# Second-layer FFN: far down-products added to x two rows per DMA, with ScalarE and VectorE steps reordered in the first and last paired blocks

A Trainium2 kernel in raw Bass, reviewed for correctness before it was run.

## The reference

~~~python
import math
import jax, jax.numpy as jnp
from jax import lax
import numpy as np
D_MODEL = 1024
BATCH = 1
SEQ = 1024
DEPTH = 2
GRID_W = 64
CTX_LEN = 256
N_MIXERS = 2
MIXER_MLA = 0
MIXER_CONV = 1
N_HEADS = 8
QK_NOPE = 128
QK_ROPE = 64
V_HEAD = 128
Q_LORA = 256
KV_LORA = 128
CONV_W = 3
D_FF = ((8 * D_MODEL + 3 * 256 - 1) // (3 * 256)) * 256
ROPE_THETA = 10000.0
NORM_EPS = 1e-6
Q_BLOCK = 128
ATTN_SCALE = 1.0 / math.sqrt(QK_NOPE + QK_ROPE)
N_MLA_LAYERS = (DEPTH + N_MIXERS - 1) // N_MIXERS
N_CONV_LAYERS = DEPTH // N_MIXERS
kernel_name = "hybrid_mla_shortconv_dit_block"
def rmsnorm(x, w):
    xf = x.astype(jnp.float32)
    y = xf * lax.rsqrt(jnp.mean(xf * xf, axis=-1, keepdims=True) + NORM_EPS)
    return (y * w.astype(jnp.float32)).astype(x.dtype)
def modulate(h, shift, scale):
    return h * (1 + scale) + shift
def axial_angles(n_tok):
    rows = n_tok // GRID_W
    row, col = jnp.meshgrid(jnp.arange(rows), jnp.arange(GRID_W), indexing="ij")
    row = row.reshape(-1).astype(jnp.float32)
    col = col.reshape(-1).astype(jnp.float32)
    n_freq = QK_ROPE // 4
    freqs = ROPE_THETA ** (-jnp.arange(n_freq, dtype=jnp.float32) / n_freq)
    return row[:, None] * freqs, col[:, None] * freqs
def rotate_half(x, ang):
    x1, x2 = jnp.split(x, 2, axis=-1)
    cos, sin = jnp.cos(ang), jnp.sin(ang)
    return jnp.concatenate([x1 * cos - x2 * sin, x2 * cos + x1 * sin], axis=-1)
def axial_rope(x, ang_row, ang_col):
    extra = x.ndim - 3
    shp = (ang_row.shape[0],) + (1,) * extra + (ang_row.shape[1],)
    xr, xc = jnp.split(x.astype(jnp.float32), 2, axis=-1)
    out = jnp.concatenate([rotate_half(xr, ang_row.reshape(shp)),
                           rotate_half(xc, ang_col.reshape(shp))], axis=-1)
    return out.astype(x.dtype)
def mla_qkv(h, w_dq, q_norm, w_uq, w_dkv, kv_norm, w_ukv):
    b, n, _ = h.shape
    q = (rmsnorm(h @ w_dq, q_norm) @ w_uq).reshape(b, n, N_HEADS, QK_NOPE + QK_ROPE)
    kv_a = h @ w_dkv
    kv = (rmsnorm(kv_a[..., :KV_LORA], kv_norm) @ w_ukv).reshape(b, n, N_HEADS, QK_NOPE + V_HEAD)
    return (q[..., :QK_NOPE], q[..., QK_NOPE:],
            kv[..., :QK_NOPE], kv_a[..., KV_LORA:], kv[..., QK_NOPE:])
def attend(q_nope, q_rope, k_nope, k_rope, v):
    s = (jnp.einsum("bqhd,bkhd->bhqk", q_nope, k_nope)
         + jnp.einsum("bqhr,bkr->bhqk", q_rope, k_rope))
    p = jax.nn.softmax(s.astype(jnp.float32) * ATTN_SCALE, axis=-1).astype(v.dtype)
    return jnp.einsum("bhqk,bkhd->bqhd", p, v)
def mla_mixer(h_lat, h_ctx, w_dq, q_norm, w_uq, w_dkv, kv_norm, w_ukv, w_o,
              ang_row, ang_col, with_ctx_out):
    b, n, _ = h_lat.shape
    qn_l, qr_l, kn_l, kr_l, v_l = mla_qkv(h_lat, w_dq, q_norm, w_uq, w_dkv, kv_norm, w_ukv)
    qr_l = axial_rope(qr_l, ang_row, ang_col)
    kr_l = axial_rope(kr_l, ang_row, ang_col)
    qn_c, qr_c, kn_c, kr_c, v_c = mla_qkv(h_ctx, w_dq, q_norm, w_uq, w_dkv, kv_norm, w_ukv)
    k_nope = jnp.concatenate([kn_c, kn_l], axis=1)
    k_rope = jnp.concatenate([kr_c, kr_l], axis=1)
    v = jnp.concatenate([v_c, v_l], axis=1)
    nb = n // Q_BLOCK
    def to_blocks(t):
        return jnp.moveaxis(t.reshape(b, nb, Q_BLOCK, *t.shape[2:]), 1, 0)
    o = lax.map(lambda q: attend(q[0], q[1], k_nope, k_rope, v), (to_blocks(qn_l), to_blocks(qr_l)))
    o = jnp.moveaxis(o, 0, 1).reshape(b, n, N_HEADS * V_HEAD)
    y_lat = o @ w_o
    y_ctx = None
    if with_ctx_out:
        o_c = attend(qn_c, qr_c, kn_c, kr_c, v_c)
        y_ctx = o_c.reshape(b, h_ctx.shape[1], N_HEADS * V_HEAD) @ w_o
    return y_lat, y_ctx
def short_conv(h, w_in, w_conv, w_out):
    b_g, c_g, xv = jnp.split(h @ w_in, 3, axis=-1)
    u = lax.conv_general_dilated(c_g * xv, w_conv[:, None, :], window_strides=(1,),
                                 padding=[(CONV_W // 2, CONV_W // 2)],
                                 dimension_numbers=("NWC", "WIO", "NWC"),
                                 feature_group_count=D_MODEL)
    return (b_g * u) @ w_out
def swiglu(h, w_gate, w_up, w_down):
    return (jax.nn.silu(h @ w_gate) * (h @ w_up)) @ w_down
def setup_inputs(seed: int = 0) -> dict:
    key = jax.random.key(seed)
    ks = jax.random.split(key, 24)
    f32 = jnp.float32
    def nrm(k, shape, scale):
        return jax.random.normal(k, shape, f32) * scale
    def gain(k, shape):
        return 1.0 + 0.02 * jax.random.normal(k, shape, f32)
    d = D_MODEL
    return {
        "x": nrm(ks[0], (BATCH, SEQ, d), 1.0),
        "c": nrm(ks[1], (BATCH, d), 1.0),
        "ctx": nrm(ks[2], (BATCH, CTX_LEN, d), 1.0),
        "c_ctx": nrm(ks[3], (d,), 1.0),
        "ada_w": nrm(ks[4], (DEPTH, d, 6 * d), 0.5 * d ** -0.5),
        "ada_b": nrm(ks[5], (DEPTH, 6 * d), 0.02),
        "norm_mix": gain(ks[6], (DEPTH, d)),
        "norm_ffn": gain(ks[7], (DEPTH, d)),
        "mla_w_dq": nrm(ks[8], (N_MLA_LAYERS, d, Q_LORA), d ** -0.5),
        "mla_q_norm": gain(ks[9], (N_MLA_LAYERS, Q_LORA)),
        "mla_w_uq": nrm(ks[10], (N_MLA_LAYERS, Q_LORA, N_HEADS * (QK_NOPE + QK_ROPE)), Q_LORA ** -0.5),
        "mla_w_dkv": nrm(ks[11], (N_MLA_LAYERS, d, KV_LORA + QK_ROPE), d ** -0.5),
        "mla_kv_norm": gain(ks[12], (N_MLA_LAYERS, KV_LORA)),
        "mla_w_ukv": nrm(ks[13], (N_MLA_LAYERS, KV_LORA, N_HEADS * (QK_NOPE + V_HEAD)), KV_LORA ** -0.5),
        "mla_w_o": nrm(ks[14], (N_MLA_LAYERS, N_HEADS * V_HEAD, d), (N_HEADS * V_HEAD) ** -0.5),
        "conv_w_in": nrm(ks[15], (N_CONV_LAYERS, d, 3 * d), d ** -0.5),
        "conv_w": nrm(ks[16], (N_CONV_LAYERS, CONV_W, d), CONV_W ** -0.5),
        "conv_w_out": nrm(ks[17], (N_CONV_LAYERS, d, d), d ** -0.5),
        "ffn_w_gate": nrm(ks[18], (DEPTH, d, D_FF), d ** -0.5),
        "ffn_w_up": nrm(ks[19], (DEPTH, d, D_FF), d ** -0.5),
        "ffn_w_down": nrm(ks[20], (DEPTH, D_FF, d), D_FF ** -0.5),
        "final_norm": gain(ks[21], (d,)),
    }
def reference(x, c, ctx, c_ctx, ada_w, ada_b, norm_mix, norm_ffn,
              mla_w_dq, mla_q_norm, mla_w_uq, mla_w_dkv, mla_kv_norm, mla_w_ukv, mla_w_o,
              conv_w_in, conv_w, conv_w_out, ffn_w_gate, ffn_w_up, ffn_w_down, final_norm):
    d = D_MODEL
    ang_row, ang_col = axial_angles(x.shape[1])
    silu_c = jax.nn.silu(c)
    silu_cc = jax.nn.silu(c_ctx)
    for i in range(DEPTH):
        mixer = i % N_MIXERS
        j = i // N_MIXERS
        ctx_live = any(k % N_MIXERS == MIXER_MLA for k in range(i + 1, DEPTH))
        sh1, sc1, g1, sh2, sc2, g2 = jnp.split((silu_c @ ada_w[i] + ada_b[i])[:, None, :], 6, axis=-1)
        n_ctx_mod = 6 if ctx_live else (2 if mixer == MIXER_MLA else 0)
        mc = None
        if n_ctx_mod:
            mc = jnp.split(silu_cc @ ada_w[i][:, :n_ctx_mod * d] + ada_b[i][:n_ctx_mod * d], n_ctx_mod)
        h = modulate(rmsnorm(x, norm_mix[i]), sh1, sc1)
        if mixer == MIXER_MLA:
            h_c = modulate(rmsnorm(ctx, norm_mix[i]), mc[0], mc[1])
            y, y_c = mla_mixer(h, h_c, mla_w_dq[j], mla_q_norm[j], mla_w_uq[j], mla_w_dkv[j],
                               mla_kv_norm[j], mla_w_ukv[j], mla_w_o[j], ang_row, ang_col, ctx_live)
        else:
            y = short_conv(h, conv_w_in[j], conv_w[j], conv_w_out[j])
            y_c = None
            if ctx_live:
                h_c = modulate(rmsnorm(ctx, norm_mix[i]), mc[0], mc[1])
                y_c = short_conv(h_c, conv_w_in[j], conv_w[j], conv_w_out[j])
        x = x + g1 * y
        x = x + g2 * swiglu(modulate(rmsnorm(x, norm_ffn[i]), sh2, sc2),
                            ffn_w_gate[i], ffn_w_up[i], ffn_w_down[i])
        if ctx_live:
            ctx = ctx + mc[2] * y_c
            ctx = ctx + mc[5] * swiglu(modulate(rmsnorm(ctx, norm_ffn[i]), mc[3], mc[4]),
                                       ffn_w_gate[i], ffn_w_up[i], ffn_w_down[i])
    return rmsnorm(x, final_norm)
_drawn_inputs = setup_inputs
def setup_inputs(seed=0):
    import zlib
    import numpy as np
    out = dict(_drawn_inputs(seed))
    spreads = {}
    factors = {'ctx': 6.91,
     'norm_mix': 4.946,
     'norm_ffn': 6.331,
     'mla_q_norm': 8.0,
     'mla_kv_norm': 8.0,
     'final_norm': 2.752}
    for name, (base, spread) in spreads.items():
        noise = np.random.default_rng([zlib.crc32(name.encode()), seed]).standard_normal(out[name].shape)
        drawn = base * np.exp(spread * noise) if base else spread * noise
        out[name] = __import__('jax').numpy.asarray(drawn.astype(out[name].dtype))
    for name, factor in factors.items():
        out[name] = (out[name] * factor).astype(out[name].dtype)
    return out
~~~

## The kernel before

This version passed the check below.

Parts that the change does not touch are left out, as marked.

~~~python
from collections import defaultdict
from contextlib import ExitStack
import numpy as np
import concourse.bass as bass
from concourse import mybir
F32 = mybir.dt.float32
F32R = mybir.dt.float32r
ALU = mybir.AluOpType
ACT = mybir.ActivationFunctionType
AX_X = mybir.AxisListType.X
P = 128
D = 1024
T = 1024
TC = 256
TK = T + TC
KD = D // P
HT = 512
HEADS = 8
NOPE, ROPE, VH = 128, 64, 128
QL, KVL = 256, 128
QK = QL // P
FF = 2816
FFN_BLOCKS = FF // (2 * P)
CONV_BLOCKS = D // (2 * P)
EPS = 1e-6
SCALE = float(1.0 / np.sqrt(NOPE + ROPE))
KT = TK // P
HW = 2 * P + P + 2 * P
SHIFT1, SCALE1, GATE1, SHIFT2, SCALE2, GATE2 = range(6)
N_PE_MOD = 2 * KD
N_ATT_MOD = 4 * KD
PRO_TILES = 4
W_KV, W_KR, W_Q0, W_Q1 = range(PRO_TILES)
MASK16 = [(p + 16) % 32 for p in range(32)]
COND = 32
SEL_BANK = (4, 5)
# ... lines 37 to 55 left out
RING_KINDS = ("T", "OH", "B", "W", "R", "Q")
SPLIT_KINDS = {"T", "W", "Q"}
QUERY_STAGE = (("W", 0), ("R", 0), ("R", 1), ("Q", 0), ("Q", 1))
FOLLOW_AT = {4: ("W", 0), 6: ("Q", 0), 8: ("Q", 1)}
NORM_AT = {4: 0, 8: 1, 12: 2}
MOD_AT = {5: 0, 7: 1}
MOD_LAST = {1: (2, 0), 3: (2, 1), 5: (3, 0), 7: (3, 1)}
PARTS_AT = {6: (0,), 7: (1,), 8: (2,), 9: (3,), 0: (4,), 1: (5, 6), 2: (7,), 3: (8,), 4: (9, 10), 5: (11,)}
EXP_AT = {9: 0, 2: 1, 4: 2, 6: 3}
EARLY_PARTS = 4
# ... lines 66 to 111 left out
PRE_ITEMS = [("HW", -3, 0), ("UV", -3, 0), ("W", -3, 0), ("R", -3, 0), ("Q", -3, 0)]
FIRST_ITEMS = ([item for n in range(9) for item in
# ... lines 114 to 120 left out
QUERY_B_SUM, QUERY_B_ROWS = ("S", 0, 2), ("S", 0, 3)
QUERY_B_DIAG, QUERY_B_LAST = ("M", 0, 0), ("M", 0, 1)
TOK_ORDER = (2, 0, 1)
# ... lines 124 to 127 left out
J_XA, J_CTX, J_XB, J_QA, J_KVC, J_KVA, J_KVB, J_QB, J_MIX = range(9)
# ... lines 129 to 140 left out
AFTER = [(mod_col(0, SHIFT2), 2), (mod_col(1, SHIFT1), 3), (mod_col(1, SHIFT2), 4)]
GATES = [mod_col(0, GATE1), mod_col(0, GATE2), mod_col(1, GATE1), mod_col(1, GATE2)]
A, B = 0, 1
# ... lines 144 to 147 left out
CONV_AT = PRO_TILES + 8 + 6 * FFN_BLOCKS
# ... lines 149 to 172 left out
GATE, UP = 0, 1
WINO = FFN_BLOCKS - 1
KH = KD // 2
PRODUCTS = ((GATE, "A11"), (GATE, "A12"), (UP, "A11"), (UP, "A12"), (GATE, "S2"), (GATE, "S3"), (UP, "S2"),
            (UP, "S3"), (GATE, "S1"), (UP, "S1"), (GATE, "A22"), (UP, "A22"), (GATE, "S4"), (UP, "S4"))
PRODUCTS_END = ((GATE, "A11"), (GATE, "A12"), (UP, "A11"), (UP, "A12"), (GATE, "S2"), (GATE, "S3"), (UP, "S2"),
                (UP, "S3"), (GATE, "A22"), (UP, "A22"), (GATE, "S1"), (UP, "S1"), (GATE, "S4"), (UP, "S4"))
WINO_B = {"A11": "B11", "A12": "B21", "S4": "B22", "A22": "T4", "S1": "T1", "S2": "T2", "S3": "T3"}
SUMS = ("S3", "S1", "S2", "S4")
N_PROD = len(PRODUCTS)
READS = (("C11", GATE), ("C11", UP), ("U2", GATE), ("U3", GATE), ("U2", UP), ("U3", UP), ("U5", GATE), ("C22", GATE),
         ("U5", UP), ("C22", UP), ("C21", GATE), ("C21", UP), ("C12", GATE), ("C12", UP))
READS_END = (("C11", GATE), ("C11", UP), ("U2", GATE), ("U3", GATE), ("U2", UP), ("U3", UP), ("C21", GATE),
             ("C21", UP), ("U5", GATE), ("C22", GATE), ("U5", UP), ("C22", UP), ("C12", GATE), ("C12", UP))
READ_OF = {"C11": "A12", "U2": "S2", "U3": "S3", "C22": "S1", "U5": "S1", "C21": "A22", "C12": "S4"}
LAST_READ = {"A12": "C11", "S2": "U2", "S3": "U3", "S1": "C22", "A22": "C21", "S4": "C12"}
CORNERS = ("C11", "C22", "C21", "C12")
CORNERS_END = ("C11", "C21", "C22", "C12")
CORNER_F = {"C11": 0, "C12": 0, "C21": 1, "C22": 1}
CORNER_HALF = {"C11": 0, "C12": 1, "C21": 0, "C22": 1}
# ... lines 193 to 216 left out
TILES = tile_stream()
TILE_N = {key: n for n, (key, _, _) in enumerate(TILES)}
TILE_SLOT = {key: slot for key, _, slot in TILES}
# ... lines 220 to 222 left out
PJ_CONV = PJ_F0 + 8
PJ_F1 = PJ_CONV + 12 * CONV_BLOCKS
GL_F0 = 16
GL_CONV = GL_F0 + 4 * FFN_BLOCKS
GL_F1 = GL_CONV + 4 * CONV_BLOCKS
DOWN = 2
DUO_FIRST = tuple((mat, name) for mat in (GATE, UP) for name in ("A11", "A12")) \
    + tuple((mat, name) for name in ("S2", "S3", "S1", "S4", "A22") for mat in (GATE, UP))
DUO = ((GATE, "A11"), (UP, "A11"), (DOWN, "P1"), (GATE, "A12"), (UP, "A12"), (DOWN, "P6"), (GATE, "S2"), (UP, "S2"),
       (DOWN, "P7"), (GATE, "S3"), (UP, "S3"), (DOWN, "P4"), (GATE, "S1"), (UP, "S1"), (DOWN, "P2"), (GATE, "S4"),
       (UP, "S4"), (DOWN, "P5"), (GATE, "A22"), (UP, "A22"), (DOWN, "P3"))
DUO_LAST = ((GATE, "A11"), (UP, "A11"), (DOWN, "P1"), (GATE, "A12"), (UP, "A12"), (DOWN, "P6"), (GATE, "S2"),
            (DOWN, "P7"), (UP, "S2"), (DOWN, "P4"), (GATE, "S3"), (DOWN, "P2"), (UP, "S3"), (DOWN, "P5"), (GATE, "A22"),
            (DOWN, "P3"), (UP, "A22"), (GATE, "S1"), (UP, "S1"), (GATE, "S4"), (UP, "S4"))
DUO_END = WINO - 1
DUO_RING = [(n, key) for n in range(WINO) for key in (DUO_FIRST if n == 0 else DUO_LAST if n == DUO_END else DUO)]
DUO_AT = {at: N_PROD * WINO + n for n, at in enumerate(DUO_RING)}
DUO_PROD = {at: N_PROD * WINO + n + 1 for n, at in enumerate(at for at in DUO_RING if at[1][0] != DOWN)}
DOWNS = ("P1", "P6", "P7", "P4", "P2", "P5", "P3")
DOWN_B = {"P1": "C11", "P6": "T2", "P7": "T3", "P4": "T4", "P2": "C21", "P5": "C12", "P3": "C22"}
DOWN_X = {"P1": (0, A), "P6": (0, B), "P7": (4, B), "P4": (4, A), "P2": (0, A), "P5": (4, B), "P3": (0, B)}
CHAIN = ("A11", "S2", "S3", "A22")
FAR = ("P1", "P6", "P4", "P5")
NEAR = ("P7", "P2", "P3")
KEPT = ("A11", "S2", "S3")
DUO_CORNERS, DUO_CORNERS_END = ("C11", "C22", "C12", "C21"), ("C11", "C21", "C22", "C12")
READ_AT = {"C11": "A12", "C22": "S1", "C12": "S4", "C21": "A22"}
TOPS = ("C11", "C22", "T3", "C12", "T2", "C21", "T4")
LOWS = ("C11", "T2", "T3", "C21", "T4", "C12", "C22")
T_SUMS = ("T3", "C12", "T2", "T4")
KEPT_F0, CORNER_IN_F0, PAIR_TOP_F0 = 2 * WINO, 14 * WINO, 4 * WINO
W_SUMS = ("P5", "P6", "P7", "P3")
# ... lines 255 to 268 left out
def w_sum_n(n, name):
    return 4 * (n - 1) + W_SUMS.index(name) + 1
def far_n(n, name, m):
    return 16 * (n - 1) + 4 * FAR.index(name) + m
UNITS = ((A, 0), (A, 1), (B, 0), (B, 1))
PAIR_A = [(f, k) for k in range(KD - 2) for f in range(2)] + [(f, k) for f in range(2) for k in range(KD - 2, KD)]
PAIR_B = [(0, 0), (0, 1), (0, 2), (1, 0)] + [(f, k - 2 * f) for k in range(3, KD) for f in (1, 0)] + [(1, KD - 2), (1, KD - 1)]
CONV_E = (("c", A, 0), ("x", A, 0), ("b", A, 0), ("c", A, 1), ("x", A, 1), ("b", A, 1),
          ("c", B, 0), ("x", B, 0), ("c", B, 1), ("x", B, 1), ("b", B, 0), ("b", B, 1))
E_AT = {key: n for n, key in enumerate(CONV_E)}
CS_AT = {key: n for n, key in enumerate(key for key in CONV_E if key[0] != "x")}
ZM_AT = {key: n for n, key in enumerate(key for key in CONV_E if key[0] == "x")}
N_F0_MOD = 6 * KD
ROWS_OF = {s: range(6 * s - 6, 6 * s) for s in range(1, WINO - 1)}
CONV_FIRST = (("c", 0), ("x", 0), ("b", 0), ("c", 1), ("x", 1), ("b", 1))
CONV_SLOT = {("c", 0): 0, ("x", 0): 1, ("b", 0): 6, ("c", 1): 2, ("x", 1): 3, ("b", 1): 7}
PASSES = HEADS // 2 - 1
QT = HT // 2
QUARTER = (slice(HT, HT + QT), slice(HT + QT, T))
PART = (slice(0, QT), slice(QT, HT))
def near_xe(n, name, m):
    return 8 * (D_F1 + 2) + 12 * (n - 1) + 4 * NEAR.index(name) + m + 1
D_END = down_at(2 * WINO - 1) + 2
def dn_at(d, m):
    return 8 * (D_F1 + 2) + m + 1 if d == D_END else 8 * d + m + 1
def xe_at(d, m):
    return near_xe(DUO_END, "P3", 3) + m + 1 if d == D_END else 8 * d + m + 1
def last_bank(m):
# ... lines 297 to 299 left out
RING_FIRST = len(ring_items(PRE_ITEMS + FIRST_ITEMS))
RING_PASS = len(ring_items([item for gb in range(4) for item in group_script(gb, False)]))
RING_LAST = len(ring_items([item for gb in range(4) for item in group_script(gb, True)]))
LAST_QUERY = RING_FIRST + PASSES * RING_PASS - 1
RING_ALL = RING_FIRST + PASSES * RING_PASS + RING_LAST + 1
PREP = {(1, 1): ("wo", 0), (1, 3): ("wo", 1), (1, 4): ("o", 0, A), (1, 6): ("o", 1, A),
        (1, 8): ("o", 2, A), (1, 9): ("o", 3, A), (2, 1): ("wo", 2), (2, 6): ("wo", 3), (3, 3): ("o", 0, B), (3, 4): ("o", 1, B), (3, 5): ("o", 2, B), (3, 6): ("o", 3, B)}
PREP_LOW = {((2, 7) if what == ("wo", 3) else at): what for at, what in PREP.items()}
def build(nc, x_t, ctx_t, cc, c_row, ada_pe, ada_rows, vec, consts, rope, head_w, stream, out_t):
# ... lines 309 to 373 left out
    kvf = sb("kvf", [TK], F32, X0)
    bias_row = sb("bias_row", [HT], F32, X0 + 9216)
    cond = sb("cond", [KD, COND], F32, X0 + 11264)
    one_col = sb("one_col", [COND], F32, X0 + 12288)
    sq4 = [sq[0], sq[1], rstd[1], rsb[1]]
    pbuf = sb("pbuf", [8, TK], F32, A0)
# ... lines 380 to 386 left out
    inv_hi, inv_lo = sb("inv_hi", [4, P], F32R, Q0 + 8192), sb("inv_lo", [4, P], F32R, B0 + 24576)
    ones_r = sb("ones_r", [P], F32R, X0 + 11264)
    rinv_hi, rinv_lo = sb("rinv_hi", [4], F32R, X0 + 11776), sb("rinv_lo", [4], F32, X0 + 11808)
    inv_rows = sb("inv_rows", [HT], F32, Q0 + 10240)
    assert Q0 + 12288 <= W1
    olat = sb("olat", [HT], F32, X0 + 9216)
    hraw = sb("hraw", [HW + P], F32, W1)
    hw_hi, hw_lo = pair("hw", [HW], W1 + 3072)
    wa_hi, wa_lo = pair("wa", [QK, P], X0 + 5120)
    uv = [pair(f"uv{p}", [P], X0 + 7168 + 1024 * p) for p in range(2)]
    x = sb("x", [KD, T], F32, K0)
    h = sb("h_hi", [KD, T], F32R, B0), sb("h_lo", [KD, T], F32R, H0 + 2048)
    w_hi, w_lo = pair("w", [8, D], K0 + 32768)
    wo_lo = sb("wo_lo", [HEADS // 2, D], F32R, A0 + 55296)
    G0 = K0 + 32768 + 65536
    g_hi, g_lo = pair("g", [2, T], G0)
    G1 = G0 + 16384
    ab = [sb(f"ab{k}", [HT], F32, G1 + 2048 * k) for k in range(2)]
    assert G1 + 4096 <= R0 + 8192, (G1, R0)
    row_f = sb("row_f", [D], F32, X0 + 8192)
    mod_raw_f = sb("mod_raw_f", [D], F32, G1)
    sq_a = [sb(f"sq_a{k}", [HT], F32, X0 + 8192 + 2048 * k) for k in range(2)]
    acc_a = {J_MIX + 2: sb("acc_a0", [HT], F32, N0), J_MIX + 6: sb("acc_a1", [HT], F32, N0 + 6144)}
    bsb = [sb(f"bsb{f}", [HT], F32, X0 + 2048 * f) for f in range(2)]
    zb = [sb(f"zb{f}", [T + 2], F32, X0 + 4096 + 4128 * f) for f in range(2)]
    far = [*(sb(f"far{k}", [HT], F32, X0 + 8192 + 2048 * k) for k in range(2)),
           *(sb(f"far{k}", [HT], F32, G1 + 2048 * (k - 2)) for k in range(2, 4))]
    LO4 = K0 + 65536 + 16384
    pairs_at = {"K": (G1 + 4096, H0), "X0": (LO4, LO4 + 2048), "Y0": (LO4 + 4096, LO4 + 6144),
                "X1": (G0 + 2048, G0 + 10240), "Y1": (G0 + 6144, G0 + 14336), "X2": (G0, G0 + 8192),
                "Y2": (G0 + 4096, G0 + 12288)}
    pair_full = {name: [sb(f"pf_{name}{k}", [HT], F32, at[k]) for k in range(2)] for name, at in pairs_at.items()}
    pair_op = {name: [sb(f"po_{name}{k}", [HT], F32R, at[k]) for k in range(2)] for name, at in pairs_at.items()}
    def home(n, what):
        if what == "C11":
            return "K"
        return {"T2": "X", "C12": "X", "C21": "X", "T3": "Y", "C22": "Y", "T4": "Y"}[what] \
            + str((n + {"T2": 0, "T3": 0, "C12": -1, "C22": -1, "C21": 1, "T4": 1}[what]) % 3)
    op_hi, op_lo = sb("op_hi", [4, HT], F32R, N0), sb("op_lo", [4, HT], F32R, N0 + 8192)
    op_full = sb("op_full", [4, HT], F32, N0 + 8192)
    w_hi_f, w_lo_f = sb("w_hi_f", [8, D], F32, K0 + 32768), sb("w_lo_f", [8, D], F32, K0 + 65536)
    g_full = [sb("g_full0", [2, T], F32, G0), sb("g_full1", [2, T], F32, G0 + 8192)]
    rq = sb("rq", [4, D], F32, W1)
    part_u = [sb("part_ug", [HT], F32, G1 + 4096), sb("part_uu", [HT], F32, H0)]
    o_hi = {(0, A): sb("o_hi0a", [4, HT], F32R, Q0), (0, B): sb("o_hi0b", [4, HT], F32R, X0),
            (1, A): sb("o_hi1a", [4, HT], F32R, B0), (1, B): sb("o_hi1b", [4, HT], F32R, A0 + 55296)}
    def slabs(t, at):
        return t[:, at:at + 2, :].rearrange("p s (q n) -> p (s q) n", n=HT)
    def duo_src(n, mat, name):
        if name in ("S2", "P7"):
            return op_full[:, DUO_AT[n, (mat, name)] % 4, :]
        if mat == DOWN:
            f, part = {"P1": (0, 0), "P6": (0, 0), "P4": (1, 1), "P2": (1, 0), "P5": (0, 1), "P3": (1, 0)}[name]
            return w_hi_f[:, 4 + f, part * HT:(part + 1) * HT]
        tile, part = {"A11": (0, 0), "S3": (0, 0), "A12": (0, 1), "S4": (0, 1), "S1": (1, 0), "A21": (1, 0),
                      "A22": (1, 1)}[name]
        return rq[:, 2 * mat + tile, part * HT:(part + 1) * HT]
# ... lines 444 to 462 left out
    ps = ctx.enter_context(nc.psum_tensor("ps", [P, 8, 512], F32))
    flat = ps[:].rearrange("p b n -> p (b n)")
    def sem(name):
        return ctx.enter_context(nc.semaphore("s_" + name))
# ... lines 467 to 481 left out
    sqd, sqa, st_sum, st_sd, st_dg, st_bc, st_rs, n_lo = (
        sem(n) for n in "sqd sqa st_sum st_sd st_dg st_bc st_rs n_lo".split())
    t_hi, t_lo, pj, dn, xe = (sem(n) for n in ("t_hi", "t_lo", "pj", "dn", "xe"))
    kv_sq, q_sq, kr_t, kr_sh, kr_rot, kv_done, kr_done, q_done, tok_t, tok_h, tok_done = (
        sem(n) for n in "kv_sq q_sq kr_t kr_sh kr_rot kv_done kr_done q_done tok_t tok_h tok_done".split())
    hw_h, hw_l, uv_h, uv_l, rg, ra, rd, s_mm, mx, ex, ri, pv, ol_r, ol_l, q_sh, q_rot, q_ready = (
        sem(n) for n in "hw_h hw_l uv_h uv_l rg ra rd s_mm mx ex ri pv ol_r ol_l q_sh q_rot q_ready".split())
    o_h, sil, gm, cs, zm, gl, fin = (sem(n) for n in ("o_h", "sil", "gm", "cs", "zm", "gl", "fin"))
    v = sem("v")
    wait_end = sem("wait_end")
    in_q = [sem(f"in_q{n}") for n in range(4)]
    in_dn = [sem("in_dn0"), sem("in_dn1")]
    op_h, op_l, op_sum, prod = sem("op_h"), sem("op_l"), sem("op_sum"), sem("prod")
    b_sum, b_h, b_l, b_set = sem("b_sum"), sem("b_h"), sem("b_l"), sem("b_set")
    part_1, part_in, corner_act, corner_full, corner_top, dn_h, dn_l = (
        sem(n) for n in "part_1 part_in corner_act corner_full corner_top dn_h dn_l".split())
    in_cv, cv_h, cv_l = [sem(f"in_cv{n}") for n in range(6)], sem("cv_h"), sem("cv_l")
    warmed, sv_ctx, sel_set = sem("warmed"), sem("sv_ctx"), sem("sel_set")
    gp = sem("gp")
    modf_c = sem("modf_c")
    h_mul, h_top = sem("h_mul"), sem("h_top")
    sq_end, fin_a, fin_p = sem("sq_end"), sem("fin_a"), sem("fin_p")
    dn_q, xe_q = sem("dn_q"), sem("xe_q")
    down_p, pair_low, pair_sum, w_sum = (sem(n) for n in "down_p pair_low pair_sum w_sum".split())
    kept, corner_in, pair_top = part_1, part_in, corner_top
    far_set, far_in = sem("far_set"), [sem(f"far_in{k}") for k in range(4)]
    def ring_free(eng, at):
        was = at - 4 - N_PROD * WINO
        if was < 0:
            eng.wait_ge(prod, at - 3)
            return
        n, key = DUO_RING[was]
        if key[0] == DOWN:
            eng.wait_ge(down_p, down_pd(n, key[1]))
        else:
            eng.wait_ge(prod, DUO_PROD[n, key])
    def far_landed(eng, n, name, m):
        at = far_n(n, name, m)
        eng.wait_ge(far_in[at % 4], 16 * (at // 4 + 1))
    def down_read(eng, n, name, m):
        at = DOWNS.index(name)
        if at == 0 and n == 1:
            eng.wait_ge(xe, xe_at(D_F1 + 1, 4 + m))
            return
        was_n, was = (n - 1, DOWNS[-1]) if at == 0 else (n, DOWNS[at - 1])
        if was in FAR:
            eng.wait_ge(far_set, far_n(was_n, was, m) + 1)
        else:
            eng.wait_ge(xe, near_xe(was_n, was, m))
    sq_last = [tmp[0], tmp[1], ab[0], ab[1]]
    HALF = (slice(0, HT), slice(HT, T))
    ALL = slice(None)
    def acc_of(j):
        if j == J_XB:
            return rstd[0]
        if j in acc_a:
            return acc_a[j]
# ... lines 539 to 549 left out
    SOURCES = {"a": (x0[0], x0_hi[0], x0_lo[0], HT, 0), "ctx": (ctx_sb, ctx_hi, ctx_lo, TC, KD),
# ... lines 551 to 585 left out
    def _(sp):
        C = Counts()
# ... lines 588 to 719 left out
        def duo_in(n):
            s = WINO + n
            if n == DUO_END:
                sp.wait_ge(down_p, down_pd(n, "P2"))
                down_raw_in(n)
                return
# ... lines 726 to 730 left out
            if n == 0:
                sp.wait_ge(dn, 8 * (D_F1 + 2))
                down_raw_in(n)
            sp.wait_ge(op_l, DUO_AT[n, (UP, "A22")] + 1)
            quad_in(s + 1, UP, 1)
            if n > 0:
                sp.wait_ge(op_l, DUO_AT[n, (DOWN, "P3")] + 1)
                down_raw_in(n)
        stream_in(12, 14)
# ... lines 740 to 768 left out
    def _(pe):
        C = Counts()
# ... lines 771 to 951 left out
        def out_part(d, m):
# ... lines 953 to 957 left out
            if place >= 4 and not (d == 2 and m < 4):
                pe.wait_ge(xe, place - 3)
            out = ps[:, out_bank(d, m), :]
            low = wo_lo if pair_n == 0 else w_lo
# ... lines 962 to 1066 left out
        def bank_free(d, m):
            if 8 * d + m >= 4:
                pe.wait_ge(xe, 8 * d + m - 3)
        def down(d, slots, g, cols):
            for m in range(KD):
# ... lines 1072 to 1198 left out
        def down_last(d):
            pe.wait_ge(pair_low, low_n(DUO_END, "C22"))
            for m in (0, 1, 2, 3, 4, 6, 7, 5):
                if m < 4:
                    pe.wait_ge(xe, xe_at(d - 1, m + 4))
                elif m == 4:
                    pe.wait_ge(st_sd, J_MIX + 7)
# ... lines 1206 to 1262 left out
        def duo_product(n, mat, name, job=None):
            at = DUO_AT[n, (mat, name)]
            pe.wait_ge(op_l, at + 1)
            if mat == DOWN:
                what = DOWN_B[name]
                pe.wait_ge(pair_low, low_n(n - 1, what))
                for m in range(4):
                    down_read(pe, n, name, m)
                    mm3(ps[:, 4 + m, :], (op_hi, op_lo), (ALL, at % 4, slice(m * P, (m + 1) * P)),
                        pair_op[home(n - 1, what)], ALL, True, True, name not in ("P1", "P2", "P5")).then_inc(down_p, 1)
                return
            bank_read_duo(n, mat, name)
# ... lines 1275 to 1283 left out
        def down_end_duo():
            for at, corner in enumerate(("C11", "C21")):
                pe.wait_ge(pair_low, low_n(DUO_END, corner))
                for m in range(4):
                    if at == 0:
                        pe.wait_ge(xe, near_xe(DUO_END, "P3", m))
                    last = mm3(ps[:, 4 + m, :], (w_hi, w_lo), (ALL, 4 + at, slice(m * P, (m + 1) * P)),
                               pair_op[home(DUO_END, corner)], ALL, at == 0, at == 1)
                    if at == 1:
                        last.then_inc(dn, 1)
            for m in range(4, KD):
                pe.wait_ge(xe, xe_at(D_END, m - 4))
                for f, corner in enumerate(("C11", "C21")):
                    last = mm3(ps[:, m, :], (w_hi, w_lo), (ALL, 4 + f, slice(m * P, (m + 1) * P)),
# ... lines 1298 to 1383 left out
    def _(act):
        C = Counts()
# ... lines 1386 to 1510 left out
        def mods_to_place(i):
            C.add("mod_p", 8)
            act.wait_ge(mod_p, C.at("mod_p"))
            copy(cols_of(mods, i * 8 + N_PE_MOD, 8), mod_new[:]).then_inc(mod_out, 1)
            C.add("mod_out")
        act.wait_ge(in_small, 64)
# ... lines 1517 to 1584 left out
        def squares_of(j, d, m):
            act.wait_ge(xe, xe_at(d, m))
            squares(j, m, x[:, m, HALF[j % 2]], HT)
        def h_top_of(turn, half, k):
            shift, _ = AFTER[turn]
            act.wait_ge(h_mul, KD * (2 * turn + half) + k + 1)
            nc.scalar.activation(h[0][:, k, HALF[half]], tmp[k % 2][:], ACT.Identity,
                                 bias=mods[:, shift + k:shift + k + 1], scale=1.0).then_inc(h_top, 1)
        def silu_of(phase, blk, unit):
            act.wait_ge(pj, unit_pj(phase, blk, unit) - 1)
# ... lines 1595 to 1597 left out
        def h_full_of(turn, k):
            shift, _ = AFTER[turn]
            act.wait_ge(h_mul, KD * (2 * turn + B) + k + 1)
            nc.scalar.activation(b_full[k // KH][:, k % KH, :], tmp[k % 2][:], ACT.Identity,
                                 bias=mods[:, shift + k:shift + k + 1], scale=1.0).then_inc(b_set, 1)
            act.wait_ge(b_set, KD * (turn // 2) + k + 1)
            copy(h[0][:, k, HALF[B]], b_full[k // KH][:, k % KH, :]).then_inc(h_top, 1)
# ... lines 1605 to 1625 left out
        def part_copy(s, mat):
            act.wait_ge(prod, product_n(s, mat, "A11") + 1)
            if s > 0:
                act.wait_ge(part_in, read_n(s - 1, "C12", mat))
            copy(part_u[mat][:], ps[:, product_bank(s, mat, "A11"), :]).then_inc(part_1, 1)
        def down_top(s, f):
            act.wait_ge(in_dn[f], 16 * (s + 1))
# ... lines 1633 to 1719 left out
        def duo_top(n, mat, name):
            at = DUO_AT[n, (mat, name)]
            if mat == DOWN:
                if name in W_SUMS:
                    act.wait_ge(w_sum, w_sum_n(n, name))
                else:
                    act.wait_ge(in_dn[0 if name == "P1" else 1], 16 * (WINO + n))
            elif name in SUMS:
                act.wait_ge(op_sum, sum_n(WINO + n, mat, name))
# ... lines 1729 to 1732 left out
        def duo_tops(n, first, end):
            order = DUO_FIRST if n == 0 else DUO_LAST if n == DUO_END else DUO
            for key in order[first:end]:
                duo_top(n, *key)
        def keep(n, mat, name):
            act.wait_ge(prod, DUO_PROD[n, (mat, name)])
            if n > 0:
                act.wait_ge(down_p, down_pd(n, {"A11": "P1", "S2": "P6", "S3": "P7"}[name]))
            place = home(n, {"A11": "C11", "S2": "C12", "S3": "C22"}[name])
            copy(pair_full[place][mat][:], ps[:, duo_bank(mat, name), :]).then_inc(kept, 1)
        def pair_gate(n, corner):
            place = pair_full[home(n, corner)][GATE][:]
            if corner == "C21":
                act.wait_ge(prod, DUO_PROD[n, (GATE, "A22")])
                if n > 0:
                    act.wait_ge(down_p, down_pd(n, "P5"))
                src = ps[:, duo_bank(GATE, "A22"), :]
            else:
                act.wait_ge(corner_in, read_at(n, corner, GATE))
                src = place
            nc.scalar.activation(place, src, ACT.Silu).then_inc(corner_act, 1)
        def pair_split(n, what, summed=False):
            if summed:
                act.wait_ge(pair_sum, t_sum_n(n, what))
            else:
                act.wait_ge(corner_full, duo_corner(n, what))
            place = home(n, what)
            copy(pair_op[place][0][:], pair_full[place][1][:]).then_inc(pair_top, 1)
        def far_out(n, name):
            for m in range(4):
                at = far_n(n, name, m)
                act.wait_ge(down_p, down_pd(n, name) - 3 + m)
                if at >= 4:
                    act.wait_ge(far_in[at % 4], 16 * (at // 4))
                row = DOWN_X[name][0] + m
                nc.scalar.mul(far[at % 4][:], ps[:, 4 + m, :], mods[:, GATES[3] + row:GATES[3] + row + 1])\
                    .then_inc(far_set, 1)
        def duo_first():
            keep(0, GATE, "A11")
            duo_tops(0, 4, 6)
            b_top("f1", "T1")
            pair_gate(0, "C11")
            keep(0, UP, "A11")
            duo_tops(0, 6, 8)
            pair_split(0, "C11")
            for n, (name, mat) in enumerate((("S2", GATE), ("S2", UP), ("S3", GATE), ("S3", UP))):
                keep(0, mat, name)
                duo_tops(0, n + 8, n + 9)
            b_top("f1", "T4")
            duo_tops(0, 12, 13)
            pair_gate(0, "C22")
            duo_tops(0, 13, 14)
            pair_split(0, "C22")
            duo_tops(1, 0, 1)
            pair_gate(0, "C12")
            duo_tops(1, 1, 2)
            for what in ("T3", "C12", "T2"):
                pair_split(0, what, True)
            pair_gate(0, "C21")
            duo_tops(1, 2, 3)
            pair_split(0, "C21")
        def duo_block(n, jobs_a):
            if n == 0:
                duo_first()
                return
            duo_tops(n, 3, 4)
            pair_split(n - 1, "T4", True)
            duo_tops(n, 4, 6)
            far_out(n, "P1")
            keep(n, GATE, "A11")
            keep(n, UP, "A11")
            duo_tops(n, 6, 8)
            pair_gate(n, "C11")
            far_out(n, "P6")
            if n == DUO_END:
                duo_last(jobs_a)
                return
            duo_tops(n, 8, 10)
            pair_split(n, "C11")
            keep(n, GATE, "S2")
            duo_tops(n, 10, 11)
            keep(n, UP, "S2")
            duo_tops(n, 11, 13)
            keep(n, GATE, "S3")
            duo_tops(n, 13, 14)
            keep(n, UP, "S3")
            duo_tops(n, 14, 15)
            far_out(n, "P4")
            duo_tops(n, 15, 16)
            pair_gate(n, "C22")
            duo_tops(n, 16, 18)
            pair_split(n, "C22")
            duo_tops(n, 18, 19)
            pair_gate(n, "C12")
            duo_tops(n, 19, 21)
            far_out(n, "P5")
# ... lines 1829 to 1834 left out
        def duo_last(jobs_a):
# ... lines 1836 to 1850 left out
            duo_tops(n, 17, 18)
            act.wait_ge(op_l, DUO_AT[n, (DOWN, "P3")] + 1)
            for f in range(2):
                act.wait_ge(in_dn[f], 16 * 2 * WINO)
# ... lines 1855 to 2017 left out
    def _(dve):
        C = Counts()
# ... lines 2020 to 2040 left out
        nc.vector.memset(cond[:], 0.0).then_inc(const_set, 1)
        def scale_vec(row, mod_scale, w):
            return nc.vector.scalar_tensor_tensor(out=svec[:, row, :], in0=mod_scale, scalar=1.0,
                                                  in1=norm_w[:, w * KD:(w + 1) * KD], op0=ALU.add, op1=ALU.mult)
# ... lines 2045 to 2152 left out
        def to_x(d, m, gate):
# ... lines 2154 to 2161 left out
            nc.vector.scalar_tensor_tensor(out=x[:, m, HALF[half]], in0=ps[:, out_bank(d, m), :],
                                           scalar=mods[:, gate + m:gate + m + 1], in1=x[:, m, HALF[half]],
                                           op0=ALU.mult, op1=ALU.add).then_inc(xe, 1)
        def low(phase, blk, name, f):
            key = (phase, blk, name, f)
# ... lines 2167 to 2178 left out
        def mods_ready():
            first = slice(N_PE_MOD, N_PE_MOD + N_ATT_MOD - 8)
            dve.wait_ge(mod_out, HEADS // 2 - 1)
            own(nc.vector.tensor_tensor(mods[:, first], mods[:, first], adab[:, first], ALU.add))
            scale_vec(2, mods[:, mod_col(0, SCALE2):mod_col(0, SCALE2) + KD], 1).then_inc(sv_set, 1)
        def head_lo(gb):
            C.add("hw_h")
# ... lines 2186 to 2267 left out
        own(nc.vector.tensor_tensor(mods[:, KD:2 * KD], both[:, 0, :], adab[:, KD:2 * KD], ALU.add))
        scale_vec(1, mods[:, KD:2 * KD], 0).then_inc(sv_set, 1)
        own(nc.vector.tensor_tensor(ctx_mod[:, KD:2 * KD], both[:, 1, :], adab[:, KD:2 * KD], ALU.add))
        scale_vec(0, ctx_mod[:, KD:2 * KD], 0).then_inc(sv_ctx, 1)
# ... lines 2272 to 2604 left out
        def ffn_wino(phase, turn, gate, job_b, job_a):
# ... lines 2606 to 2626 left out
            for s in range(WINO):
                wino_block(s, gate, job_a)
                if s == WINO - 2:
                    dve.wait_ge(modf_c, N_F0_MOD)
                    own(nc.vector.tensor_tensor(mods[:, 48:96], mods[:, 48:96], adab[:, 48:96], ALU.add))
                    scale_vec(3, mods[:, mod_col(1, SCALE1):mod_col(1, SCALE1) + KD], 2).then_inc(sv_set, 1)
                    scale_vec(4, mods[:, mod_col(1, SCALE2):mod_col(1, SCALE2) + KD], 3).then_inc(sv_set, 1)
        def duo_low(n, mat, name):
            at = DUO_AT[n, (mat, name)]
# ... lines 2636 to 2669 left out
        def corner_part(n, corner, mat):
            dve.wait_ge(prod, DUO_PROD[n, (mat, READ_AT[corner])])
            dve.wait_ge(kept, kept_n(n, mat, {"C11": "A11", "C22": "S3", "C12": "S2"}[corner]))
            place = pair_full[home(n, corner)][mat][:]
            nc.vector.tensor_tensor(place, place, ps[:, duo_bank(mat, READ_AT[corner]), :], ALU.add)\
# ... lines 2675 to 2689 left out
        def pair_diff(n, what):
            c11, c12, c22, c21, t2 = (pair_full[home(n, name)][1][:] for name in ("C11", "C12", "C22", "C21", "T2"))
            dst = pair_full[home(n, what)][1][:]
            if n == 0:
                dve.wait_ge(dn, 8 * (D_F1 + 2))
            else:
                dve.wait_ge(down_p, down_pd(n, {"T3": "P4", "C12": "P5", "T2": "P2", "T4": "P3"}[what]))
            if what == "T3":
                dve.wait_ge(corner_full, duo_corner(n, "C12"))
# ... lines 2699 to 2707 left out
            ins.then_inc(pair_sum, 1)
        def near_out(n, name, gate):
            first, half = DOWN_X[name]
            for m in range(4):
# ... lines 2712 to 2717 left out
                nc.vector.scalar_tensor_tensor(out=x[:, row, HALF[half]], in0=ps[:, 4 + m, :],
                                               scalar=mods[:, gate + row:gate + row + 1], in1=x[:, row, HALF[half]],
                                               op0=ALU.mult, op1=ALU.add).then_inc(xe, 1)
        def duo_first(gate):
            b_part("f1", "T4")
# ... lines 2723 to 2763 left out
        def duo_block(n, gate, job_a):
# ... lines 2765 to 2790 left out
            duo_lows(n, 9, 11)
            near_out(n, "P7", gate)
            duo_lows(n, 11, 15)
            down_sum(n, "P3")
            duo_lows(n, 15, 16)
            corner_part(n, "C22", GATE)
            duo_lows(n, 16, 17)
            corner_part(n, "C22", UP)
            near_out(n, "P2", gate)
            duo_lows(n, 17, 18)
            pair_mult(n, "C22")
# ... lines 2802 to 2807 left out
                pair_diff(n, what)
            duo_lows(n, 20, 21)
            pair_lower(n, "C11")
            duo_lows(n + 1, 0, 2)
            pair_mult(n, "C21")
            duo_lows(n + 1, 2, 3)
            near_out(n, "P3", gate)
        def duo_last(gate, job_a):
            n = DUO_END
            down_sum(n, "P7")
            duo_lows(n, 7, 8)
            corner_part(n, "C11", GATE)
            duo_sums(n, UP)
            duo_lows(n, 8, 9)
            corner_part(n, "C11", UP)
            pair_mult(n, "C11")
            pair_lower(n - 1, "T4")
            duo_lows(n, 9, 10)
            pair_lower(n - 1, "C12")
            pair_lower(n - 1, "C22")
            duo_lows(n, 10, 11)
            near_out(n, "P7", gate)
            duo_lows(n, 11, 12)
            down_sum(n, "P3")
            duo_lows(n, 12, 15)
            near_out(n, "P2", gate)
            duo_lows(n, 15, 16)
            pair_lower(n, "C11")
            duo_lows(n, 16, 18)
            for f in range(2):
                dve.wait_ge(dn_h, 2 * WINO + f + 1)
                lo_part(w_lo[:, 4 + f, :], w_lo_f[:, 4 + f, :], w_hi[:, 4 + f, :]).then_inc(dn_l, 1)
            near_out(n, "P3", gate)
            duo_lows(n, 18, 20)
            pair_mult(n, "C21")
            pair_lower(n, "C21")
            duo_lows(n, 20, 21)
            corner_part(n, "C22", GATE)
            for m in range(KD):
                to_x(D_END, m, gate)
# ... lines 2848 to 3039 left out
    def _(pool):
        C = Counts()
        def add_squares(j, m, cols):
            C.add("sqd", 2 if m == 1 else 1)
            pool.wait_ge(sqd, C.at("sqd"))
            C.add("sqa")
            nc.gpsimd.tensor_tensor(acc_of(j)[:, 0:cols], acc_of(j)[:, 0:cols], sq_of(j, C.n["sqa"])[:, 0:cols],
                                    ALU.add).then_inc(sqa, 1)
            pool.wait_ge(sqa, C.at("sqa"))
        def rotate(a, b, half, done):
            pool.wait_ge(in_tab, 16)
            nc.gpsimd.tensor_tensor(a, a, tab[:, 0, HALF[half]], ALU.mult).then_inc(gp, 1)
            nc.gpsimd.tensor_tensor(b, b, tab[:, 1, HALF[half]], ALU.mult).then_inc(gp, 1)
            C.add("gp", 2)
            pool.wait_ge(gp, C.at("gp"))
            nc.gpsimd.tensor_tensor(a, a, b, ALU.add).then_inc(done, 1)
        pool.wait_ge(kr_sh, 1)
        rotate(rsb[1][:], rsh[1][:], 0, kr_rot)
        def rotate_queries(k):
            C.add("q_sh")
            pool.wait_ge(q_sh, C.at("q_sh"))
            rotate(qsb[k][:], qsh[k][:], k, q_rot)
        def group(gb, last_pass):
# ... lines 3063 to 3068 left out
                rotate_queries(k)
        passes = HEADS // 2 - 1
        with pool.Fori(0, passes) as i:
            C.enter(i, {"q_sh": 2, "gp": 4})
            for gb in range(4):
                group(gb, False)
            C.leave(passes)
        for gb in range(4):
            group(gb, True)
        def squares_sum(j):
            for m in range(1, KD):
                add_squares(j, m, HT)
        squares_sum(J_MIX)
        squares_sum(J_MIX + 1)
        for j in range(J_MIX + 2, J_MIX + 6):
            squares_sum(j)
        for n in range(1, WINO):
            for name in FAR:
                for m in range(4):
                    at = far_n(n, name, m)
                    row, half = DOWN_X[name][0] + m, DOWN_X[name][1]
                    if name == "P5":
                        pool.wait_ge(xe, near_xe(n, "P7", m))
                    elif n == 1:
                        pool.wait_ge(xe, xe_at(D_F1 + half, row))
                    elif name == "P4":
                        far_landed(pool, n - 1, "P4", m)
                    else:
                        pool.wait_ge(xe, near_xe(n - 1, "P2" if name == "P1" else "P3", m))
                    pool.wait_ge(far_set, at + 1)
                    nc.gpsimd.dma_start(x[:, row, HALF[half]], far[at % 4][:], accum_op=ALU.add)\
                        .then_inc(far_in[at % 4], 16)
        squares_sum(J_MIX + 6)
        def add_last(q, m):
            C.add("sqd", 2 if m == 1 else 1)
            pool.wait_ge(sqd, C.at("sqd"))
            C.add("sqa")
            total = acc[(J_MIX + 7) % 2][:, PART[q]]
            nc.gpsimd.tensor_tensor(total, total, sq[C.n["sqa"] % 2][:, PART[q]], ALU.add).then_inc(sqa, 1)
            pool.wait_ge(sqa, C.at("sqa"))
        for q in range(2):
            for m in range(1, KD // 2):
                add_last(q, m)
        for q in range(2):
            pool.wait_ge(st_rs, J_MIX + 8 + q)
            for m in range(KD - 2, KD):
                pool.wait_ge(fin_a, 2 * q + m - KD + 3)
                nc.gpsimd.tensor_tensor(x[:, m, QUARTER[q]], x[:, m, QUARTER[q]], rstd[B][:, PART[q]], ALU.mult)\
                    .then_inc(fin_p, 1)
def kernel(x, c, ctx, c_ctx, ada_w, ada_b, norm_mix, norm_ffn, mla_w_dq, mla_q_norm, mla_w_uq, mla_w_dkv,
# ... lines 3119 to 3175 left out
    aps = [nc.dram_tensor(name, a.shape, F32, kind="ExternalInput").ap() for name, a in arrays.items()]
    out_t = nc.dram_tensor("out_t", (D, T), F32, kind="ExternalOutput").ap()
# ... lines 3178 to 3181 left out
~~~

## The change

The four single-row `far` staging buffers become two two-row buffers over the same bytes. Each accumulating DMA from GpSimd then carries two rows of `x`, which halves the DMA count and needs two `far_in` semaphores instead of four. In `duo_first` ScalarE keeps the UP half of A11 sooner, splits C11 later and gates C21 before the three summed splits. In `duo_last` VectorE drains P7 before the C12 and C22 lower parts, so that the PSUM banks come free sooner.

~~~diff
--- before.py
+++ after.py
@@ -408,10 +408,9 @@
     sq_a = [sb(f"sq_a{k}", [HT], F32, X0 + 8192 + 2048 * k) for k in range(2)]
     acc_a = {J_MIX + 2: sb("acc_a0", [HT], F32, N0), J_MIX + 6: sb("acc_a1", [HT], F32, N0 + 6144)}
     bsb = [sb(f"bsb{f}", [HT], F32, X0 + 2048 * f) for f in range(2)]
     zb = [sb(f"zb{f}", [T + 2], F32, X0 + 4096 + 4128 * f) for f in range(2)]
-    far = [*(sb(f"far{k}", [HT], F32, X0 + 8192 + 2048 * k) for k in range(2)),
-           *(sb(f"far{k}", [HT], F32, G1 + 2048 * (k - 2)) for k in range(2, 4))]
+    far = [sb("far0", [2, HT], F32, X0 + 8192), sb("far1", [2, HT], F32, G1)]
     LO4 = K0 + 65536 + 16384
     pairs_at = {"K": (G1 + 4096, H0), "X0": (LO4, LO4 + 2048), "Y0": (LO4 + 4096, LO4 + 6144),
                 "X1": (G0 + 2048, G0 + 10240), "Y1": (G0 + 6144, G0 + 14336), "X2": (G0, G0 + 8192),
                 "Y2": (G0 + 4096, G0 + 12288)}
@@ -503,9 +502,9 @@
     sq_end, fin_a, fin_p = sem("sq_end"), sem("fin_a"), sem("fin_p")
     dn_q, xe_q = sem("dn_q"), sem("xe_q")
     down_p, pair_low, pair_sum, w_sum = (sem(n) for n in "down_p pair_low pair_sum w_sum".split())
     kept, corner_in, pair_top = part_1, part_in, corner_top
-    far_set, far_in = sem("far_set"), [sem(f"far_in{k}") for k in range(4)]
+    far_set, far_in = sem("far_set"), [sem(f"far_in{k}") for k in range(2)]
     def ring_free(eng, at):
         was = at - 4 - N_PROD * WINO
         if was < 0:
             eng.wait_ge(prod, at - 3)
@@ -515,10 +514,10 @@
             eng.wait_ge(down_p, down_pd(n, key[1]))
         else:
             eng.wait_ge(prod, DUO_PROD[n, key])
     def far_landed(eng, n, name, m):
-        at = far_n(n, name, m)
-        eng.wait_ge(far_in[at % 4], 16 * (at // 4 + 1))
+        two = far_n(n, name, m) // 2
+        eng.wait_ge(far_in[two % 2], 16 * (two // 2 + 1))
     def down_read(eng, n, name, m):
         at = DOWNS.index(name)
         if at == 0 and n == 1:
             eng.wait_ge(xe, xe_at(D_F1 + 1, 4 + m))
@@ -1762,34 +1761,35 @@
             for m in range(4):
                 at = far_n(n, name, m)
                 act.wait_ge(down_p, down_pd(n, name) - 3 + m)
                 if at >= 4:
-                    act.wait_ge(far_in[at % 4], 16 * (at // 4))
+                    act.wait_ge(far_in[at // 2 % 2], 16 * (at // 4))
                 row = DOWN_X[name][0] + m
-                nc.scalar.mul(far[at % 4][:], ps[:, 4 + m, :], mods[:, GATES[3] + row:GATES[3] + row + 1])\
+                nc.scalar.mul(far[at // 2 % 2][:, at % 2, :], ps[:, 4 + m, :], mods[:, GATES[3] + row:GATES[3] + row + 1])\
                     .then_inc(far_set, 1)
         def duo_first():
             keep(0, GATE, "A11")
+            keep(0, UP, "A11")
             duo_tops(0, 4, 6)
             b_top("f1", "T1")
             pair_gate(0, "C11")
-            keep(0, UP, "A11")
             duo_tops(0, 6, 8)
-            pair_split(0, "C11")
             for n, (name, mat) in enumerate((("S2", GATE), ("S2", UP), ("S3", GATE), ("S3", UP))):
                 keep(0, mat, name)
                 duo_tops(0, n + 8, n + 9)
+                if n == 1:
+                    pair_split(0, "C11")
             b_top("f1", "T4")
             duo_tops(0, 12, 13)
             pair_gate(0, "C22")
             duo_tops(0, 13, 14)
             pair_split(0, "C22")
             duo_tops(1, 0, 1)
             pair_gate(0, "C12")
             duo_tops(1, 1, 2)
+            pair_gate(0, "C21")
             for what in ("T3", "C12", "T2"):
                 pair_split(0, what, True)
-            pair_gate(0, "C21")
             duo_tops(1, 2, 3)
             pair_split(0, "C21")
         def duo_block(n, jobs_a):
             if n == 0:
@@ -2822,12 +2822,12 @@
             corner_part(n, "C11", UP)
             pair_mult(n, "C11")
             pair_lower(n - 1, "T4")
             duo_lows(n, 9, 10)
+            near_out(n, "P7", gate)
+            duo_lows(n, 10, 11)
             pair_lower(n - 1, "C12")
             pair_lower(n - 1, "C22")
-            duo_lows(n, 10, 11)
-            near_out(n, "P7", gate)
             duo_lows(n, 11, 12)
             down_sum(n, "P3")
             duo_lows(n, 12, 15)
             near_out(n, "P2", gate)
@@ -3083,22 +3083,21 @@
         for j in range(J_MIX + 2, J_MIX + 6):
             squares_sum(j)
         for n in range(1, WINO):
             for name in FAR:
-                for m in range(4):
-                    at = far_n(n, name, m)
-                    row, half = DOWN_X[name][0] + m, DOWN_X[name][1]
+                for m in (0, 2):
+                    two, first, half = far_n(n, name, m) // 2, DOWN_X[name][0] + m, DOWN_X[name][1]
                     if name == "P5":
-                        pool.wait_ge(xe, near_xe(n, "P7", m))
+                        pool.wait_ge(xe, near_xe(n, "P7", m + 1))
                     elif n == 1:
-                        pool.wait_ge(xe, xe_at(D_F1 + half, row))
+                        pool.wait_ge(xe, xe_at(D_F1 + half, first + 1))
                     elif name == "P4":
                         far_landed(pool, n - 1, "P4", m)
                     else:
-                        pool.wait_ge(xe, near_xe(n - 1, "P2" if name == "P1" else "P3", m))
-                    pool.wait_ge(far_set, at + 1)
-                    nc.gpsimd.dma_start(x[:, row, HALF[half]], far[at % 4][:], accum_op=ALU.add)\
-                        .then_inc(far_in[at % 4], 16)
+                        pool.wait_ge(xe, near_xe(n - 1, "P2" if name == "P1" else "P3", m + 1))
+                    pool.wait_ge(far_set, 2 * two + 2)
+                    nc.gpsimd.dma_start(x[:, first:first + 2, HALF[half]], far[two % 2][:], accum_op=ALU.add)\
+                        .then_inc(far_in[two % 2], 16)
         squares_sum(J_MIX + 6)
         def add_last(q, m):
             C.add("sqd", 2 if m == 1 else 1)
             pool.wait_ge(sqd, C.at("sqd"))
~~~

## The check

The check is the build for the chip, then a run in the instruction-level simulator with its race detector on. The run must end, and the outputs must be finite and agree with the reference within bounds. The ways it can end:

A. it passes
B. a data race: two accesses to the same memory (SBUF, PSUM or DRAM) that nothing orders, a PSUM bank conflict among them
C. a semaphore race: a wait that different increments can meet, or an increment or clear that is not ordered with a wait and can change what the wait sees
D. deadlock or hang: instructions wait on each other for ever, whether the build finds the cycle, the simulator stops, or the run times out
E. NaN or inf turns up in an output or on the way
F. wrong values: finite, but they differ from the reference by more than the check allows
G. a read of memory that was never written or still holds another tile's data, or an access out of bounds
H. the build refuses the kernel: no space, an operand or instruction that the hardware rules do not allow, or a check of the builder such as low-precision accumulation
I. the chip stops the program with an error

## The review, before the run

**Far buffers, addresses.** The old slots were X0+8192, X0+10240, G1 and G1+2048, chosen by `at % 4`. The new choice is `far[at // 2 % 2][:, at % 2, :]`. For at = 0, 1, 2, 3 it gives the same four addresses, so overlaps with `sq_a`, `ab` and `row_f` do not change.

**Far buffers, reuse by ScalarE.** ScalarE waits `far_in[at // 2 % 2] >= 16 * (at // 4)`.
- at = 4 and 5 are two = 2, buffer 0, and wait for 16, which is the DMA of two = 0.
- at = 6 and 7 wait for 16 on `far_in[1]`, which is two = 1.
- at = 8 waits for 32 on `far_in[0]`, which is two = 0 and 2.

DMA two = 2 is issued after `far_set >= 6`. That count exists only after ScalarE saw two = 0 land. So increments on one `far_in` never overlap, and no wait can be met by a mix of DMAs.

**DMA source.** `pool.wait_ge(far_set, 2 * two + 2)` covers both rows. No unwritten half is read.

**DMA destination.** `x[:, first:first + 2, HALF[half]]` matches the [P, 2, 512] source.
- The waits now name the second row: `near_xe(..., m + 1)`, or `xe_at(D_F1 + half, first + 1)` for n = 1. `xe` counts rows in order, so both rows are covered.
- P4 uses `far_landed(pool, n - 1, "P4", m)`, which is the same pair.

**`far_landed`.** `two // 2 + 1` counts the DMAs on that semaphore. For P5 in block 1, m = 2: at = 14, two = 7, `far_in[1] >= 64`, the fourth DMA there. Correct. A caller asking for one row now waits for two, which is stronger. A hidden line indexing `far_in[2]` would break the build, but the helper makes that unlikely.

**GpSimd cycles.** The pair needs one more row from the same `far_out` or `near_out` loop. Those loops wait only on earlier far DMAs and on PE, so no cycle appears.

**Counters in `duo_first`.** `kept` still runs A11 gate, A11 up, S2, S3. `corner_act` still runs C11, C22, C12, C21. `pair_top` still follows `TOPS`.

**Early `keep(0, UP, "A11")`.** ScalarE now waits for the third product before it makes tops 4 and 5. `DUO_FIRST` is G A11, G A12, U A11, U A12, G S2. Tops 0 to 3 exist before `duo_first`, and S2 is only the fifth product. This hangs only if VectorE blocks on low 4 before work that U A11 needs, such as a `to_x` that frees a bank. The hidden VectorE order leaves that open, but lows for the fifth product naturally come later.

**Late C11 split.** It now follows the UP S2 product and top 9. `pair_mult` C11 comes earlier, and the consumer P1 is in block 1. It would hang only if VectorE ran `pair_lower(0, "C11")` before the lows for S2.

**Early C21 gate: least trusted.** For n = 0 it writes home X1 at G0+2048, the second-half columns of `g_hi`, which the ordinary block's last down products read. Formerly the summed splits stood before it, and their `pair_sum` carried the wait `dve.wait_ge(dn, 8 * (D_F1 + 2))`. Now its own wait is `prod` for gate A22. That suffices if those down products precede A22, thirteenth of fourteen, in PE order. `down_raw_in(0)` must follow the same `dn` and feed P1 early in block 1, so they very probably do. `keep(0, ..., "S2")` relies on the same kind of PE order. Gate A22 should not need T3, C12 or T2.

**`duo_last`.** P7 is product 7, and `near_out` now follows low 9. P7 needs none of lows 10 onward, nor C12 or C22. T4's lower part still precedes P4. C12 and C22 still precede P5 and P3, and the `LOWS` and `xe` orders hold.

**Numerics.** The same fp32 additions are made in the same order per row.

Chances: A 69%, B 10%, C 2%, D 11%, E 1%, F 3%, G 1%, H 3%, I 0%.

Forecast: A

## The result

The version passed the check. It also gave the right result on a Trainium2 chip.

## Which parts matter

Each of these was run through the same check:

- the change without its part at lines 507 to 520 (from `far_set, far_in = sem("far_set"), [sem(f"far_in{k}") for k in range(4)`) of the kernel before: deadlocked ("DeadlockException: Deadlock detected! / simulate(): machine quiescent with 7 timeline(s) still parked — deadlock: /   core 0 I-10094: parked on SemWait { wait: SyncWait { sync_type: semaphore, id: 211, ant_name: Some("s_op_l"), wait_mode: sem_ge_imm, wait_value: Some(172), wait_reg: None }, receive_overhead_ns: 12 }")
- the change without its part at lines 1766 to 1772 (from `act.wait_ge(far_in[at % 4], 16 * (at // 4))`) of the kernel before: was refused by the build ("AssertionError: activation free size mismatch: AP[0] has 1024 elements per partition, AP[1] has 512 elements per partition /   line 2014, in _: ffn_wino("f1", 2, D_CONV + 2 * CONV_BLOCKS - 1, J_MIX + 5, J_MIX + 6) /   line 1718, in ffn_wino: duo_block(n, jobs_a)")
- the change without its part at lines 3087 to 3100 (from `for m in range(4):`) of the kernel before: was refused by the build ("AssertionError: in_.size() = 131072, out.size() = 65536 in_.shape = (128, 2, 512), out.shape = (128, 512) /   line 3178, in kernel: build(nc, *aps, out_t) /   line 3039, in build: @block.gpsimd")

## Why

The far path holds because its four pieces now agree on the same pair of rows: the buffer, the slot that the ScalarE write picks, the GpSimd DMA and the landing wait. `far_set` still counts single rows, and the DMA waits for both rows of its pair.

**Reuse of a buffer.** ScalarE waits `far_in[at // 2 % 2]` for `16 * (at // 4)` before it overwrites a row. For at = 4 and 5 that is 16 on `far_in[0]`, the first DMA out of `far[0]`. GpSimd issues the next DMA from that buffer after `far_set` reaches 6, which needs both of those ScalarE writes. So DMAs sharing one semaphore never overlap, and a full multiple of 16 means the data has landed.

**Landing wait.** `far_landed` must name the semaphores that the DMA raises. With lines 507 to 520 left as before, the run deadlocked. The old helper takes `far_in[at % 4]`, while the new DMA raises only `far_in[two % 2]`, so `far_in[2]` and `far_in[3]` exist but never rise.

The printed waiter wants `s_op_l` at 172. `N_PROD * WINO` is 140 and `DUO_FIRST` has 14 entries, so ring place 171 is entry 17 of block 1, `(DOWN, "P5")`. That fits TensorE in `duo_product`. In VectorE's `duo_block`, `near_out(n, "P2", gate)` stands directly before `duo_lows(n, 17, 18)`, which makes that lower part.

P2 and P1 add to the same rows of `x`. A wait there on P1's row 2 would be for `far_in[2]`, which nothing raises. VectorE would then be the holder, and TensorE would be waiting for it. The body of `near_out` is partly left out and only one of seven parked timelines is printed, so this chain is inferred.

**Sizes.** The two other runs show that the buffer's shape forbids mixing old and new. The old ScalarE write offers a 1024-element destination to a 512-element source. The old DMA offers 131072 elements to 65536. Both are refused at build, so neither can become wrong data.

**Order of additions on x.** A DMA now reads and adds two rows, so its order after VectorE must cover the later one. `near_xe(n - 1, ..., m + 1)` and `xe_at(D_F1 + half, first + 1)` do. With plain `m`, this wait would not cover the second row's VectorE addition. The printed code also orders that addition by a longer way: TensorE waits on `xe` in `down_read` before the far product, ScalarE waits on `down_p`, and the DMA waits on `far_set` for both rows. By reading, plain `m` may therefore not race here (not run); the direct wait states the order without that chain. In the other direction, the new `far_landed` gives both rows of a pair the same landing count.

**The moved steps.** In `duo_first`, the order in which `kept`, `corner_act` and `pair_top` rise is unchanged.

The early `pair_gate(0, "C21")` writes at G0+2048, inside `g_hi`, and no longer stands behind the splits that wait on `pair_sum`. Its visible order is `act.wait_ge(prod, DUO_PROD[n, (GATE, "A22")])`, which protects the old data only if TensorE finished the earlier down products first. The full check with its race detector passed, so on the simulated path this ordering exists. The line that gives it is not printed.

In `duo_last`, P7 stands at place 7 of `DUO_LAST` and reads T3. Draining it before the C12 and C22 lower parts needs neither of them. `LOWS` still sees T4, C12, C22, and `xe` still sees P7, P2, P3.

**Not settled.** No run leaves out only a moved step or only the new buffer declaration. Why the reorders hold comes from reading, backed by the pass of the whole.

## On a chip

The version gave the right result on a Trainium2 chip, so the pass was confirmed there on that run. By the DMA page of the Trainium skill, an accumulating DMA reads its destination and writes it later, nothing holds the bytes in between, and another DMA's write that lands there is lost, so a chip's timing could expose a missing order on `x`. The visible waits on `xe`, and `far_landed`, cover both rows of each pair; one correct run does not prove every timing.

## The review in hindsight

The forecast was right. The step that decided it was working the counts with numbers: at = 4 and 5 wait for the first DMA on `far_in[0]`, at = 8 for two DMAs, and "increments on one `far_in` never overlap". The `far_landed` check, with at = 14 needing `far_in[1] >= 64`, covers the part whose omission deadlocked.

The review put its least trust in the early C21 gate and gave the order that would make it safe. The pass agrees, though no run isolates that move.

One thin place: it called the new helper "stronger" for a caller asking for one row, but did not say that this is forced, since one semaphore count covers both rows of the DMA, nor which step would stall if the helper kept the old index.

## What to carry to other kernels

When several transfers are merged into one, move the buffer index, the semaphore index, the wait on the producer's count and every landing wait to the new grouping together. Here a stale landing helper deadlocked, while a stale write or a stale DMA was refused for its size, so the semaphore arithmetic is what needs checking by hand. A merged accumulating DMA must be ordered after the earlier writes to every row it covers, by its own wait or by a chain of waits, since by the skill's DMA page nothing holds the destination between its read and its write.
